# A change to a kernel

A Trainium2 kernel in raw Bass. Each change is traced through the code before it is run; then its result is given, and at the end why.

## The inputs

From the reference program:

~~~python
D_MODEL = 1024
BATCH = 1
SEQ = 512
DEPTH = 2
GRID_W = 64
CTX_LEN = 256
HEAD_DIM = 64
EPS = 1e-6
HG_HEADS = 4
HG_DK = 64
HG_DV = 64
HG_WIDTH = HG_HEADS * HG_DK
HG_CHUNK = 64
SWA_HEADS = 6
SWA_KV_HEADS = 2
SWA_GROUP = SWA_HEADS // SWA_KV_HEADS
SWA_WINDOW = 128
SWA_BLOCK = 128
ROPE_BASE = 10000.0
NAT_HEADS = 6
NAT_ROWS = 8
NAT_COLS = 16
NAT_QCOLS = 16
NAT_SLAB = 32
MIX_WIDTH = HG_WIDTH + SWA_HEADS * HEAD_DIM + NAT_HEADS * HEAD_DIM
PROJ_SPLITS = (HG_WIDTH,) * 5 + (SWA_HEADS * HEAD_DIM, SWA_KV_HEADS * HEAD_DIM, SWA_KV_HEADS * HEAD_DIM) + (NAT_HEADS * HEAD_DIM,) * 3
PROJ_WIDTH = sum(PROJ_SPLITS)
PEER_HEADS = 8
PEER_NKEYS = 128
PEER_EXPERTS = PEER_NKEYS * PEER_NKEYS
PEER_DK = 256
PEER_TOPK = 16
PEER_BLOCK = 128
kernel_name = "hybrid_hgrn2_swa_natten_peer_dit"
_drawn_inputs = setup_inputs
def setup_inputs(seed: int = 0) -> dict:
    key = jax.random.key(seed)
    ks = jax.random.split(key, 19)
    D = D_MODEL
    def n(k, shape, s):
        return jax.random.normal(k, shape, jnp.float32) * s
    return {
        "x": n(ks[0], (BATCH, SEQ, D), 1.0),
        "c": n(ks[1], (BATCH, D), 1.0),
        "ctx": n(ks[2], (BATCH, CTX_LEN, D), 1.0),
        "c_ctx": n(ks[3], (D,), 1.0),
        "w_mod": n(ks[4], (DEPTH, D, 6 * D), 0.5 * D ** -0.5),
        "b_mod": n(ks[5], (DEPTH, 6 * D), 0.01),
        "norm_mix_w": 1.0 + n(ks[6], (DEPTH, D), 0.02),
        "norm_ffn_w": 1.0 + n(ks[7], (DEPTH, D), 0.02),
        "w_in": n(ks[8], (DEPTH, D, PROJ_WIDTH), D ** -0.5),
        "hgrn_lb_logits": n(ks[9], (2, DEPTH, HG_WIDTH), 0.5),
        "hgrn_norm_w": 1.0 + n(ks[10], (DEPTH, HG_WIDTH), 0.02),
        "swa_sink": n(ks[11], (DEPTH, SWA_HEADS), 1.0),
        "nat_rpb": n(ks[12], (DEPTH, NAT_HEADS, 2 * NAT_ROWS - 1, 2 * NAT_COLS - 1), 0.5),
        "w_out": n(ks[13], (DEPTH, MIX_WIDTH, D), MIX_WIDTH ** -0.5),
        "peer_wq": n(ks[14], (DEPTH, D, PEER_HEADS * PEER_DK), D ** -0.5),
        "peer_subkeys": n(ks[15], (DEPTH, PEER_HEADS, 2, PEER_NKEYS, PEER_DK // 2), (PEER_DK // 2) ** -0.5),
        "peer_u": n(ks[16], (DEPTH, PEER_EXPERTS, D), D ** -0.5),
        "peer_v": n(ks[17], (DEPTH, PEER_EXPERTS, D), 0.5),
        "final_norm_w": 1.0 + n(ks[18], (D,), 0.02),
    }
def setup_inputs(seed=0):
    import zlib
    import numpy as np
    out = dict(_drawn_inputs(seed))
    spreads = {}
    factors = {'b_mod': 3.154,
     'norm_mix_w': 6.19,
     'norm_ffn_w': 12.89,
     'hgrn_lb_logits': 6.305,
     'hgrn_norm_w': 7.176,
     'swa_sink': 8.0,
     'nat_rpb': 3.878,
     'final_norm_w': 8.366}
    for name, (base, spread) in spreads.items():
        noise = np.random.default_rng([zlib.crc32(name.encode()), seed]).standard_normal(out[name].shape)
        drawn = base * np.exp(spread * noise) if base else spread * noise
        out[name] = __import__('jax').numpy.asarray(drawn.astype(out[name].dtype))
    for name, factor in factors.items():
        out[name] = (out[name] * factor).astype(out[name].dtype)
    return out
~~~

## The kernel

This version passes the check below. Parts that the changes do not touch are left out, as marked.

~~~python
import numpy as np
import concourse.bass as bass
from concourse import mybir
from contextlib import ExitStack, contextmanager
D = 1024
P = 128
KD = D // P
CTX, SEQ, DEPTH = 256, 512, 2
TOK = CTX + SEQ
NB = TOK // P
CB = CTX // P
GRID_W, GRID_H = 64, SEQ // 64
# ... lines 13 to 15 left out
HEADS, PK, NK, TOPK = 8, 128, 128, 16
TW = 256
SLOTS = 4
TILE_F = KD * TW
MOD_TILES, IN_TILES, OUT_TILES, WQ_TILES = 24, 12, 4, 8
PASS = 2 * P
# ... lines 22 to 31 left out
def first_block(layer):
    return 0 if layer < DEPTH - 1 else CB
def gathered_passes(layer):
    return range(first_block(layer), NB - 2, 2)
def norm_after(layer, f):
    return 11 if f == first_block(layer) else 0
def queries_at(layer, f):
    return norm_after(layer, f) + 4
def gates_at(layer, f):
    return queries_at(layer, f) + (10 if f == first_block(layer) else 12)
def split_rows(layer):
    return layer == DEPTH - 1
def beside_products(layer):
    return [0] if layer < DEPTH - 1 else []
def beside_dense(layer):
# ... lines 47 to 56 stand in the diff
            have = sum(f + lead <= c for f in free)
            at += min(step, have / 2 + 0.5) if have else 0
            due.append(min(total, int(at)) if c < PK - 1 else total)
        return due
    step = total / PK
    while rows_due(step)[PK - 8] < total - 18:
        step += 1 / 64
    due = rows_due(step)
    buf, prev, last = [], [], {}
    for r in range(total):
        c = next(c for c in range(PK) if due[c] > r)
        ready = [j for j, f in enumerate(free) if f + lead <= c]
        j = min(ready, key=lambda j: last.get(j, -1))
        buf.append(j)
        prev.append(last.get(j, -1))
        last[j] = r
    return due, buf, prev
class Chain:
    def __init__(self, eng, sem):
        self.eng, self.sem, self.n, self.term = eng, sem, 0, 0
    def __call__(self, ins):
        ins.then_inc(self.sem, 1)
        self.n += 1
        self.eng.wait_ge(self.sem, self.term + self.n if not isinstance(self.term, int) else self.n + self.term)
# ... lines 81 to 88 left out
def build(nc, d, out):
    with ExitStack() as ctx:
# ... lines 91 to 94 left out
        ring = sb("ring", [P, SLOTS, TILE_F])
# ... lines 96 to 171 left out
        FIRST = 8
# ... lines 173 to 200 left out
        ROWS = 18432
        rows = view(ROWS, FIRST * TW)
# ... lines 203 to 206 left out
        GD = 4
# ... lines 208 to 213 left out
        hP = view(28672, KD, PASS)
# ... lines 215 to 218 left out
        qP = view(0, 8, PASS)
# ... lines 220 to 245 left out
        xrX, xr = xk[:, 0:4], xk[:, 4:6]
        xo = view(24576, 4, D)
# ... lines 248 to 255 stand in the diff
        vX = view(0, NV, D)
        hX = view(30720, SLOTS, PASS)
        yU = view(31744, D)
        vU = [view(o, D) for o in (3584, 4608, 22528, 23552, 0, 1024)]
# ... lines 260 to 263 left out
        def index(o):
            return arena[:, o:o + 2 * P].bitcast(U32).rearrange("p (b k) -> p b k", b=2)
# ... lines 266 to 271 stand in the diff
        gx = nc.dram_tensor("gx", (DEPTH, NB, P, P), F32).ap()
        ix = nc.dram_tensor("ix", (2, P, 2 * P), U32).ap()
        ys = nc.dram_tensor("ys", (P, D), F32).ap()
        PS = [ctx.enter_context(nc.psum_tensor(f"PS{i}", [P, 1024], F32)) for i in range(4)]
        bank = [PS[i // 2][:, 512 * (i % 2):512 * (i % 2) + 512] for i in range(8)]
# ... lines 277 to 308 left out
        def chunks3(ap):
            return ap.rearrange("p (c t) -> p c t", t=P)
# ... lines 311 to 317 stand in the diff
                        if dense is not None and not isinstance(i, int):
# ... lines 319 to 324 stand in the diff
                if base == 0:
                    four(0, True)
                    with sp.Fori(1, count // SLOTS) as i:
                        four(i, False)
                elif dense is None:
                    with sp.Fori(0, count // SLOTS) as i:
                        four(i, False)
                else:
                    four(0, False)
                    with sp.Fori(1, count // SLOTS) as i:
                        four(i, False)
                    sp.wait_ge(s["down_done"], (dense + 1) * PK)
                tally["tiles"] += count
            def tiles(src, first, end):
                for j in range(first, end):
                    n = tally["tiles"]
                    if n >= SLOTS:
                        sp.wait_ge(s["slot_free"], n - SLOTS + 1)
                    sp.dma_start(ring[:, n % SLOTS, :], src[j]).then_inc(w_ready[n % SLOTS], 16)
                    tally["tiles"] += 1
            def products(l, f):
                base, q = tally["tiles"], tally.setdefault("products", 0)
                to = hx[(f - first_block(l)) // 2]
                meet = queries_at(l, f)
                def load(i, sl, queries):
                    sp.wait_ge(s["slot_free"], i * SLOTS + (base + queries + sl - SLOTS + 1))
                    sp.dma_start(ring[:, sl, 0:D], d["experts"][l][bass.ds(i * SLOTS + sl, 1), :, 0:D].rearrange("o p f -> p (o f)")
                                 ).then_inc(w_ready[sl], 16)
                def store(i, sl):
                    sp.wait_ge(s["xgelu_done"], i * SLOTS + (q * PK + sl + 1))
                    sp.dma_start(to[bass.ds(i * (SLOTS * P * PASS) + sl * P * PASS, P * PASS), :]
                                 .rearrange("(p t) o -> p (t o)", t=PASS), hX[:, sl, :]).then_inc(hx_out[sl], 16)
# ... lines 357 to 362 left out
                for j in range(WQ_TILES):
                    sp.wait_ge(s["slot_free"], base + meet * SLOTS + j - SLOTS + 1)
                    sp.dma_start(ring[:, j % SLOTS, :], d["wq"][l][j]).then_inc(w_ready[j % SLOTS], 16)
# ... lines 366 to 373 left out
            for l in range(DEPTH):
# ... lines 375 to 381 left out
                stream(d["wq"][l], WQ_TILES)
                for f in gathered_passes(l):
                    products(l, f)
                sp.wait_ge(s["xhu_done"], tally["products"] * PK)
# ... lines 386 to 392 stand in the diff
            end = staged(pool, t)
            def const(dst, src):
                pool.dma_start(dst, src).then_inc(s["consts_in"], 16)
# ... lines 396 to 398 left out
            for dst, src in ((ident[:, :], d["ident"]), (iota[:, :], d["iota"]), (c0, d["c"]), (lbx, d["lb"])):
                const(dst, src)
# ... lines 401 to 405 left out
            for l in range(DEPTH):
# ... lines 407 to 409 left out
                for dst, src in ((bT, d["bT"][l]), (nw, d["nw"][l]),
# ... lines 411 to 414 left out
                    pool.dma_start(dst, src).then_inc(s["layer_in"], 16)
# ... lines 416 to 448 left out
                for i in range(8):
                    pool.dma_start(d["gates"][l][:, i * TW:(i + 1) * TW], late_row(l, 8 + i)).then_inc(s["gates_out"], 16)
# ... lines 451 to 455 left out
                def bias(h, qb, wait_value):
                    pool.wait_ge(s["bias_used"], wait_value)
                    for r2 in range(2):
                        x0 = NAT_ROWS - 1 - (2 * qb + r2)
                        pool.dma_start(biast[qb % 2][64 * r2:64 * r2 + 64, :],
                                       d["rpb"][l, bass.ds(h, 1), :, x0 * 64:(x0 + 8) * 64].rearrange("o c f -> (o c) f")
                                       ).then_inc(s[f"bias_in{qb % 2}"], 16)
                def masked(h, qb):
                    pool.wait_ge(s[f"bias_in{qb % 2}"], h * 64 + (32 * (qb // 2) + 32 + 16 * nbase))
# ... lines 465 to 502 left out
                def take_activations(n, b, ks):
                    src, at = hx[(b - f0) // 2], eA[:, b % 2]
                    for k in ks:
                        pool.indirect_dma_start(out=aX[n][:, k:k + 1], out_offset=None, in_=src,
                                                in_offset=bass.IndirectOffsetOnAxis(ap=at[:, k:k + 1], axis=0)
                                                ).then_inc(a_in[n][k // 32], 16)
                def take_row(dst, j, at, k):
                    pool.indirect_dma_start(out=dst, out_offset=None,
                                            in_=d["experts"].rearrange("l c p (h f) -> (l c p h) f", h=2),
                                            in_offset=bass.IndirectOffsetOnAxis(ap=at[:, k:k + 1], axis=0)
                                            ).then_inc(v_in[j], 16)
                f0 = first_block(l)
                early = beside_products(l)
                late = beside_dense(l)
                ahead = FEW if early else 0
# ... lines 518 to 523 left out
                for f in gathered_passes(l):
                    second = f > f0
# ... lines 526 to 529 left out
                    for tb in range(2):
                        pool.dma_start(gx[l, f + tb], sels[tb][:, 2, :]).then_inc(s["gx_out"], 16)
# ... lines 532 to 534 left out
                    if not second:
                        products(0)
                        products(1)
                    else:
                        pool.dma_start(ix[0], eB.rearrange("p b k -> p (b k)")).then_inc(s["ix_out"], 16)
                        pool.dma_start(ix[1], vB.rearrange("p b k -> p (b k)")).then_inc(s["ix_out"], 16)
                        pool.dma_start(gX[3], gx[l, f0]).then_inc(s["gx_in"], 16)
# ... lines 542 to 561 stand in the diff
                        pool.wait_ge(s["ix_out"], 32)
                        pool.wait_ge(s["sum_out"], 1)
                        pool.dma_start(ys, yU).then_inc(s["y_out"], 16)
# ... lines 565 to 567 left out
                        pool.wait_ge(hx_out[c], 16 * (q + 1) * PK // SLOTS)
                    pool.wait_ge(s["gx_out"], 32 * (q + 1))
                    end(f"up{l}{f}")
# ... lines 571 to 577 stand in the diff
                        pool.wait_ge(a_in[0][q], 16 * 32)
                    pool.dma_start(eA.rearrange("p b k -> p (b k)"), ix[0]).then_inc(s["ix_in"], 16)
                    pool.dma_start(vC.rearrange("p b k -> p (b k)"), ix[1]).then_inc(s["ix_in"], 16)
                for n, b in enumerate(late):
                    pool.dma_start(gX[n], gx[l, b]).then_inc(s["gx_in"], 16)
# ... lines 583 to 595 stand in the diff
                        m, e = later.pop(0)
                        if (m, e) == (2, 0):
                            pool.wait_ge(s["gfull"], dn * PK + 49)
                        take_activations(m, late[m], [e])
                    if r == due[100]:
                        pool.wait_ge(s["gfull"], dn * PK + 97)
                        for dst, src in ((gbP, d["gates"][l, 0:1, D:2 * D]),
                                         (gbX, d["gates"][l, 1:2, D:2 * D] if f0 < CB else d["fnw"])):
                            pool.dma_start(dst, src.broadcast_to([P, D])).then_inc(s["gate_in"], 16)
# ... lines 605 to 607 left out
                        for i in range(b0 - f0):
# ... lines 609 to 612 left out
                    if prev[r] < 0:
                        pool.wait_ge(s["gfull"], dn * PK + buffers_free(l)[buf[r]])
                    else:
                        pool.wait_ge(s["acc_done"], rows0 + prev[r] + 1)
# ... lines 617 to 650 left out
        def width(kind, j):
# ... lines 652 to 668 left out
        def evacuate(op, item, ps):
            kind, tl, part = item
# ... lines 671 to 691 left out
        def _(pe):
# ... lines 693 to 778 left out
            for l in range(DEPTH):
# ... lines 780 to 801 left out
                with pe.Fori(0, 2) as pr:
                    for dr in range(2):
# ... lines 804 to 848 left out
                        order = [0, 1, 2, 3, 4, 5] if dr == 0 else [1, 0, 5, 4, 3, 2]
# ... lines 850 to 872 left out
                for b in range(NB):
# ... lines 874 to 878 left out
                    src = sqk[:, b, :] if b < CB else rq
# ... lines 880 to 899 left out
                for i, b in enumerate(range(fb, NB)):
# ... lines 901 to 906 left out
                    for tl in range(OUT_TILES):
# ... lines 908 to 910 left out
                        for k in range(KD):
                            mm = pe.matmul(bank[4 + n % 4][:, 0:TW], mixT[:, k, b * P:(b + 1) * P],
                                           slot(tl)[:, k, :], start=(k == 0), stop=(k == KD - 1))
                        mm.then_inc(s["y_done"], 1)
                t["mixb"] = mb + NB - fb
                pe.wait_ge(s["y_done"], n + 1)
# ... lines 917 to 923 stand in the diff
                    with pe.Fori(0, WQ_TILES // SLOTS) as i:
                        def scores_of(h):
                            pe.wait_ge(s["pq_used"], i * 8 + (qb + 2 * h + 2))
                            if h >= 2:
                                pe.wait_ge(s["s_used"], i * 4 + (8 * ps_ + h - 1))
                            for tb in range(2):
                                for o in range(2):
                                    mm = pe.matmul(bank[4 + h % 2][:, (2 * tb + o) * P:(2 * tb + o + 1) * P],
                                                   qP[:, 2 * h + o, tb * P:(tb + 1) * P],
                                                   arena[:, bass.ds(i * (8 * P) + (SUBK + (2 * h + o) * P), P)],
                                                   start=True, stop=True)
                            mm.then_inc(s["s_done"], 1)
                        for sl in range(SLOTS):
                            tile_in(sl, i)
# ... lines 938 to 947 stand in the diff
                                    scores_of(sl - 1)
                            pe.wait_ge(s["pq_done"], i * 8 + (qb + sl * 2 + 2))
                            pe.nop().then_inc(s["slot_free"], 1)
                        scores_of(SLOTS - 1)
                        pe.wait_ge(s["pq_used"], i * 8 + (qb + 8))
                        pe.wait_ge(s["s_done"], i * 4 + (8 * ps_ + 4))
                        pe.wait_ge(s["s_used"], i * 4 + (8 * ps_ + 4))
                    t["pass"] = ps_ + 1
                for f in gathered_passes(l):
                    after, meet = norm_after(l, f), queries_at(l, f)
# ... lines 958 to 966 left out
                    def up_gathered(i, c, queried, first=False):
# ... lines 968 to 970 left out
                        for part, (w, h) in enumerate(((0, 0), (0, 1), (1, 0))):
# ... lines 972 to 974 left out
                            for k in range(KD):
                                mm = pe.matmul(bank[6 + c % 2][:, 0:PASS], u[:, k, :], hS[:, h, k, :],
                                               start=(part == 0 and k == 0), stop=(part == 2 and k == KD - 1))
# ... lines 978 to 980 left out
                    with pe.Fori(1, after + 2) as i:
                        for c in range(SLOTS):
                            up_gathered(i, c, 0)
                    norm(2)
                    with pe.Fori(after + 2, meet) as i:
# ... lines 986 to 992 stand in the diff
                    t["tiles"] = base + PK + WQ_TILES
                    t["products"] = t.get("products", 0) + 1
                    if f + 4 < NB:
                        t["split"] += 1
                    if f + 4 == NB:
                        ps_ = t["pass"] - 1
                        for tb in range(2):
                            pe.wait_ge(s["sel_ready"], 2 * ps_ + tb + 1)
                            for v in range(3):
                                mm = pe.transpose(bank[4 + tb][:, v * P:(v + 1) * P], sels[tb][:, v, :], ident[:, :])
                            mm.then_inc(s["selT_done"], 1)
                    end(f"up{l}{f}")
                for b0 in (NB - 2,):
                    ps_ = t.get("dense", 0)
                    gb = ps_ * (PASS // 4)
                    def gates_of(i, first):
                        for g in range(GD):
                            pe.wait_ge(s["rows_ready"], i * GD + (gb + g + 1))
                            if not first:
                                pe.wait_ge(s["g_used"], i * GD + (gb + g + 1 - GD))
# ... lines 1013 to 1073 left out
        def _(act):
# ... lines 1075 to 1104 left out
            def high_of_h():
                act.wait_ge(s["hT_act"], t["norm"])
                act.wait_ge(s["hT_dve"], t["norm"])
                act.activation(hS[:, 0], hP, ACT.Copy).then_inc(s["h_hi"], 1)
# ... lines 1109 to 1117 left out
            def attention(l, first):
# ... lines 1119 to 1130 left out
                def evac(i):
# ... lines 1132 to 1135 left out
                    act.activation(PT[i % 2][:, 0:w], PS[2][:, 0:w], ACT.Copy).then_inc(s["pt_ready"], 1)
# ... lines 1137 to 1149 left out
            for l in range(DEPTH):
# ... lines 1151 to 1163 left out
                with link.loop(2, 4 if l else 2) as pr:
                    own = slice(fb * P, TOK)
                    for dr in range(2):
                        def n_(per_dir, k):
                            return pr * (2 * per_dir) + (4 * l + dr) * per_dir + k
                        if dr == 0:
                            act.wait_ge(s["hg_qarg"], pr + (2 * l + 1))
                            act.activation(Qh[:, own], Qh[:, own], ACT.Exp).then_inc(s["hg_qexp"], 1)
# ... lines 1172 to 1180 left out
                        def take_late(j):
# ... lines 1182 to 1184 left out
                            act.activation(arena[32 * dr:32 * dr + 2, bass.ds(pr * (2 * D) + at, TW)],
                                           bank[6 + m % 2][0:2, 0:TW], ACT.Copy).then_inc(s["late_taken"], 1)
# ... lines 1187 to 1189 left out
                        for lv in range(LEVELS):
# ... lines 1191 to 1194 left out
                            act.activation(Dl[lv % 2][:, own], Dl[lv % 2][:, own], ACT.Exp).then_inc(s["lv_exp"], 1)
# ... lines 1196 to 1208 left out
                        act.activation(KhT, PS[0][:, 0:TOK], ACT.Copy).then_inc(s["st_kht"], 1)
# ... lines 1210 to 1238 left out
                for i, b in enumerate(range(fb, NB)):
                    act.wait_ge(s["mixT_done"], base + i + 1)
                    act.activation(mixT[:, 0:4, b * P:(b + 1) * P], bank[0].rearrange("p (k t) -> p k t", t=P),
                                   ACT.Copy).then_inc(s["mixT_used"], 1)
                    if i == 3:
                        act.wait_ge(s["x_ready"], base + 2)
# ... lines 1245 to 1251 stand in the diff
                            act.wait_ge(s["s_done"], i * 4 + (8 * ps_ + h + 1))
                            act.activation(arena[:, bass.ds(i * 2048 + (SC + 512 * h), 512)], bank[4 + h % 2], ACT.Copy
# ... lines 1254 to 1260 stand in the diff
                def gates():
                    ps_ = t.get("pass", 0)
# ... lines 1263 to 1267 left out
                norm_columns([fb, fb + 1], 1, hP)
                high_of_h()
                for f in gathered_passes(l):
                    after, meet, weights = norm_after(l, f), queries_at(l, f), gates_at(l, f)
                    if f == fb:
                        queries()
                        t["tiles"] += WQ_TILES
                    xb, x0 = t.get("products", 0) * PK, t["tiles"]
                    def high_gathered(i, c, queried, first=False):
# ... lines 1277 to 1279 left out
                        act.activation(wS[:, 2 * (c % 2), :], ring[:, c % SLOTS, 0:D], ACT.Copy).then_inc(s["xu_hi"], 1)
                    def step_gathered(i, c, queried, first=False, last=False):
# ... lines 1282 to 1286 left out
                        act.activation(hX[:, c, :], bank[6 + c % 2][:, 0:PASS], ACT.Gelu).then_inc(s["xgelu_done"], 1)
# ... lines 1288 to 1290 left out
                    if f == fb:
# ... lines 1292 to 1294 left out
                        gates()
                        with act.Fori(FIRST_GATES, after + 1) as i:
# ... lines 1297 to 1303 left out
                    norm_columns([f + 2, f + 3], 1, hP)
                    with act.Fori(after + 2, meet - 1) as i:
                        for c in range(SLOTS):
# ... lines 1307 to 1313 stand in the diff
                            step_gathered(i, c, WQ_TILES)
                    gates()
                    for c in range(SLOTS):
                        step_gathered(weights, c, WQ_TILES)
                    with act.Fori(weights + 1, PK // SLOTS - 1) as i:
# ... lines 1319 to 1327 left out
                for b0 in (NB - 2,):
                    ps_ = t.get("dense", 0)
                    gb = ps_ * (PASS // 4)
                    def weigh_group(i, g):
                        act.wait_ge(s["one_ready"], i * GD + (gb + g + 1))
                        if g >= 2 or not isinstance(i, int) or i:
                            act.wait_ge(s["one_used"], i * GD + (gb + g - 1))
# ... lines 1335 to 1338 left out
                    def copy_out(i, g):
                        act.wait_ge(s["one_used"], i * GD + (gb + g + 1))
# ... lines 1341 to 1360 left out
                    def v_high(i, c, first=False):
# ... lines 1362 to 1365 left out
                        act.activation(wS[:, 2 * (c % 2), :], ring[:, sl, D:2 * D], ACT.Copy).then_inc(s["v_hi"], 1)
                    def step(i, c, first=False, last=False):
# ... lines 1368 to 1370 left out
                        act.activation(gel[c % 2], bank[c % 2][:, 0:PASS], ACT.Gelu).then_inc(s["gelu_done"], 1)
# ... lines 1372 to 1376 left out
                        act.activation(gS_[:, 2 * (c % 2), :], gel[2 + c % 2], ACT.Copy).then_inc(s["g_hi"], 1)
# ... lines 1378 to 1399 left out
        def _(dve):
# ... lines 1401 to 1408 left out
            def norm_rows(i, src, bufs):
# ... lines 1410 to 1413 left out
                dve.tensor_scalar(bufs[i % 2], src[:, i, :], rs[:, i:i + 1], None, ALU.mult).then_inc(s["xn_ready"], 1)
# ... lines 1415 to 1432 left out
            def low_of_h():
# ... lines 1434 to 1436 left out
                dve.tensor_tensor(hS[:, 1], hP, hS[:, 0].bitcast(F32), ALU.subtract).then_inc(s["h_lo"], 1)
            def project(l, tiles):
                its = items(l, tiles)
                for n, it in enumerate(its):
                    n += t["items"]
                    if n % 2:
                        dve.wait_ge(s["proj_done"], n + 1)
                        evacuate(dve.tensor_copy, it, bank[n % 4]).then_inc(s["ev_dve"], 1)
# ... lines 1445 to 1449 left out
            def attention(l, first, nat_n):
# ... lines 1451 to 1472 left out
                def post(i):
                    (kind, head, j), c = us[i], slice(i % 4, i % 4 + 1)
                    dve.wait_ge(s["exp_done"], first + (i + 1))
                    if kind == "swa":
                        link(dve.tensor_tensor(den[:, c], rsum[:, c], esink[:, c], ALU.add))
                        link(dve.reciprocal(rden[:, c], den[:, c]))
                        col, own = head * 64 + 256, 64 * (head // 3)
                    else:
                        link(dve.reciprocal(rden[:, c], rsum[:, c]))
                        col, own = head * 64 + 256 + 384, 64
# ... lines 1483 to 1494 left out
            def head_lists(h, count):
                low = -3.0e38
                dve.wait_ge(s["s_used"], count)
# ... lines 1498 to 1541 left out
            def positions(hf, count):
# ... lines 1543 to 1591 left out
                dve.wait_ge(s["eq_want"], count)
# ... lines 1593 to 1657 left out
            for l in range(DEPTH):
# ... lines 1659 to 1669 left out
                if l == 0:
                    dve.wait_ge(s["layer_in"], 128)
                    for r in range(2):
                        dve.wait_ge(s["slot_free"], 4 * r + 4)
                        dve.tensor_copy(rows[0:2, r * D:(r + 1) * D], PS[r][0:2, :]).then_inc(s["row_taken"], 1)
# ... lines 1675 to 1693 left out
                with link.loop(2, per) as pr:
                    for dr in range(2):
                        def n_(per_dir, k):
                            return pr * (2 * per_dir) + (4 * l + dr) * per_dir + k
                        def save(way):
                            count = pr * 2 + (4 * l + way + 1)
                            dve.wait_ge(s["st_out"], count)
                            for e in range(2):
                                dst = mix[:, fb:, bass.ds(pr * P + 64 * e, 64)]
                                src = bank[4 + e][:, fb * 64:NB * 64].rearrange("p (c d) -> p c d", d=64)
# ... lines 1704 to 1708 left out
                            dve.wait_ge(s["st_saved"], count)
# ... lines 1710 to 1750 left out
                        def ops(lv):
# ... lines 1752 to 1760 left out
                            for e in range(2):
                                own = slice(64 * e, 64 * e + 64)
# ... lines 1763 to 1765 left out
                        def merge(lv):
# ... lines 1767 to 1770 left out
                            for e in range(2):
                                if lv >= 0:
# ... lines 1773 to 1775 left out
                                    src = PS[lv % 3][:, 0:TOK].rearrange(
                                        "p (c e b h) -> p c e b h", c=NB, e=2, h=1 << lv)[:, fb:, e]
                                else:
                                    dst = Asc[:, e, fb:]
                                    mk = masks[:, dr, LEVELS, :].unsqueeze(1).broadcast_to([P, nb, P])
                                    src = chunks3(PS[1 + e][:, 0:TOK])[:, fb:]
# ... lines 1782 to 1799 left out
                        order = [0, 1, 2, 3, 4, 5] if dr == 0 else [1, 0, 5, 4, 3, 2]
# ... lines 1801 to 1901 left out
                def indices(first):
                    e_to, v_to = (eA, vA) if first else (eB, vB)
# ... lines 1904 to 1908 left out
                    for tb in range(2):
                        dve.tensor_scalar(vF[:, tb], eX[:, tb], 2.0, float(2 * PK * P * l + 1), ALU.mult, ALU.add)
                        last = dve.tensor_scalar(eF[:, tb], eX[:, tb], float(PASS), pcol[:, tb:tb + 1], ALU.mult, ALU.add)
# ... lines 1912 to 1923 stand in the diff
                    used = t.setdefault("v", [0] * NV)
                    used[j] += 1
                    dve.wait_ge(v_in[j], 16 * used[j])
                    total = PS[1][:, :]
                    if k == 0:
                        op = dve.tensor_scalar(total, row, aX[n][:, 0:1], None, ALU.mult)
                    else:
                        dve.wait_ge(s["acc_done"], r)
                        op = dve.scalar_tensor_tensor(out=total, in0=row, scalar=aX[n][:, k:k + 1],
                                                      in1=total, op0=ALU.mult, op1=ALU.add)
                    op.then_inc(s["acc_done"], 1)
                    if k == P - 1:
                        dve.wait_ge(s["acc_done"], r + 1)
                        t["sums"] = t.get("sums", 0) + 1
                        dve.tensor_copy(y, total).then_inc(s["sum_out"], 1)
                        dve.wait_ge(s["sum_out"], t["sums"])
# ... lines 1940 to 1942 left out
                for f in gathered_passes(l):
                    second = f > fb
# ... lines 1945 to 1947 left out
                    norm_at, meet = 4 * norm_after(l, f), 4 * queries_at(l, f)
                    taken = {"from": 0, "steps": 0.0, "rows": 0}
                    def low_gathered(c):
                        dve.wait_ge(s["xu_hi"], xb + c + 1)
                        dve.tensor_tensor(wS[:, 2 * (c % 2) + 1, :], ring[:, c % SLOTS, 0:D], wS[:, 2 * (c % 2), :].bitcast(F32),
                                          ALU.subtract).then_inc(s["slot_free"], 1)
                    def some_steps(steps, c):
                        taken["steps"] += 0.6 if second else 1.0
                        while taken["steps"] >= 1 and taken["from"] <= c:
                            taken["steps"] -= 1
                            taken["from"] = next(steps, 0)
                    def early_row():
                        k = taken["rows"]
# ... lines 1961 to 1967 stand in the diff
                        own = retrieve(t["pass"], 0, 4 * FIRST_GATES + 1)
                        while next(own) >= 0:
                            pass
                        for c in range(norm_at):
                            low_gathered(c)
                            some_steps(own, c)
                        for _ in own:
# ... lines 1975 to 1977 left out
                        taken["from"], taken["steps"] = 0, 0.0
# ... lines 1979 to 1986 left out
                    for i in range(2):
                        norm_columns(i, f + 2 + i, 1, hP)
# ... lines 1989 to 2001 stand in the diff
                    t["pass"] += 1
                    if f + 4 < NB:
                        indices(False)
                    else:
                        for tb in range(2):
                            dve.wait_ge(s["selT_done"], 2 * t.get("dense", 0) + tb + 1)
                            dve.tensor_copy(kT[:, :, tb * P:(tb + 1) * P],
                                            bank[4 + tb][:, 0:384].rearrange("p (v t) -> p v t", v=3))
                    if f + 4 < NB:
                        low_of_h()
                    t["tiles"] += PK + WQ_TILES
                    end(f"up{l}{f}")
# ... lines 2014 to 2021 stand in the diff
                                "p (v t) -> p v t", v=2)[:, :, 0:4]
                            dve.tensor_tensor(ones2[g], iota[:, :].unsqueeze(1).unsqueeze(1).broadcast_to([P, 2, 4, P]),
# ... lines 2024 to 2031 stand in the diff
                    def v_low(c):
                        dve.wait_ge(s["v_hi"], sb_ + c + 1)
# ... lines 2034 to 2041 stand in the diff
                        r = t.get("rows", 0) - r0
                        n, k = order[r]
                        if k % 32 == 0:
                            weigh(n, k // 32, t["gates"])
                        add_row(n, yX[n], vX[:, buf[r], :], buf[r], k)
                    def step(c):
                        now = due[c] - (due[c - 1] if c else 0)
# ... lines 2049 to 2083 left out
                    dve.wait_ge(s["acc_done"], t["rows"])
# ... lines 2085 to 2160 left out
def declare(nc, arrays):
# ... lines 2162 to 2164 left out
    d["gates"] = nc.dram_tensor("gates", (DEPTH, 2, 2 * D), F32).ap()
# ... lines 2166 to 2176 left out
~~~

## The check

Each version is built for the chip and then run in the instruction-level simulator with its race detector on. The run must end, and the outputs must be finite and agree with the reference within bounds. A version can fail by a data race, a semaphore race, a deadlock, NaN or inf, wrong values, a read of memory that it has not written, or a refusal by the build. The simulator fills memory that was never written with NaN and refuses most reads of bytes that still belong to an earlier tile.

## Change 1, to the kernel above

~~~diff
--- before.py
+++ after.py
@@ -47,10 +47,12 @@
     return [b for b in range(first_block(layer), NB - 2) if b not in beside_products(layer)]
 def settled_inside(layer):
     return beside_products(layer) + beside_dense(layer)[:-1]
+def beside_gates(layer):
+    return 24 if beside_products(layer) else 0
 def buffers_free(layer):
     return [4 + 4 * j for j in range(9)]
-def row_plan(blocks, free):
-    lead, total = 2, blocks * P
+def row_plan(blocks, free, taken):
+    lead, total = 2, blocks * P - taken
     def rows_due(step):
         at, due = 0.0, []
         for c in range(PK):
@@ -248,8 +250,9 @@
         gbX = view(22528, D)
         NV = 9
         FIRST_GATES = 7
-        FEW = 64
-        SECOND_HALF = 68
+        FEW = 88
+        LEAD = 12
+        SECOND_HALF = 76
         EARLY = 24
         BUILT = 64
         yX = [view(j * D, D) for j in (9, 10, 11, 13)]
@@ -266,6 +269,8 @@
         eA, vA, eB, vB, vC = index(KEPT), index(KEPT + 256), index(34048), index(34304), index(34304)
         aX = [view(KEPT + 512, P), view(33792, P), view(12288, P), view(33792, P)]
         gX = [view(33920, P), view(34048, P), view(34176, P), view(33920, P)]
+        vG = [ring[:, 2, 0:D], ring[:, 2, D:2 * D], ring[:, 3, 0:D]]
+        gG = ring[:, 3, D:D + P]
         pcol = small[:, 80:82]
         pint = small[:, 82:84].bitcast(U32)
         hx = [nc.dram_tensor(f"hx{i}", (PK * P * PASS, 1), F32).ap() for i in range(2)]
@@ -311,7 +316,7 @@
         @block.sync
         def _(sp):
             tally = {"tiles": 0}
-            def stream(src, count, width=TILE_F, dense=None):
+            def stream(src, count, width=TILE_F, dense=None, rows=0):
                 base = tally["tiles"]
                 def four(i, first):
                     for sl in range(SLOTS):
@@ -319,6 +324,8 @@
                             sp.wait_ge(s["down_done"], i * SLOTS + (dense * PK + sl - SLOTS + 1))
                         elif not first:
                             sp.wait_ge(s["slot_free"], i * SLOTS + (base + sl - SLOTS + 1))
+                        if rows and sl == 2 and isinstance(i, int):
+                            sp.wait_ge(s["acc_done"], rows)
                         sp.dma_start(ring[:, sl, 0:width],
                                      src[bass.ds(i * SLOTS + sl, 1), :, 0:width].rearrange("o p f -> p (o f)")
                                      ).then_inc(w_ready[sl], 16)
@@ -386,7 +393,7 @@
                 sp.wait_ge(s["hT_act"], NB * (l + 1) + 2 * sum((NB - first_block(m)) // 2 for m in range(l + 1)))
                 sp.wait_ge(s["hT_dve"], NB * (l + 1) + 2 * sum((NB - first_block(m)) // 2 for m in range(l + 1)))
                 sp.dma_start(hS[:, 0].bitcast(F32), hP).then_inc(s["h_in"], 16)
-                stream(d["experts"][l], PK, dense=l)
+                stream(d["experts"][l], PK, dense=l, rows=P + beside_gates(l) if beside_gates(l) else 0)
         @block.gpsimd
         def _(pool):
             t = {}
@@ -542,20 +549,27 @@
                         rows0 = t.get("rows", 0)
                         take_activations(3, f0, range(32))
                         pool.wait_ge(s["xn_ready"], t["normed"])
+                        for r in range(LEAD):
+                            if r >= 4:
+                                pool.wait_ge(s["acc_done"], rows0 + r - 3)
+                            take_row(vU[r % 4], r % 4, vA[:, 0], r)
                         for n in range(16):
                             if n == 13:
                                 products(0)
                             pool.wait_ge(s["pq_done"], 16 * t["pass"] + n + 1)
                             take_activations(3, f0, range(32 + 2 * n, 34 + 2 * n))
                         pool.wait_ge(s["s_done"], 8 * (t["pass"] + 1))
-                        for r in range(P):
+                        for r in range(LEAD, P):
                             if r == SECOND_HALF:
                                 products(1)
-                            if r >= len(vU):
+                            j = (r - LEAD) % len(vU)
+                            if r >= LEAD + len(vU):
                                 pool.wait_ge(s["acc_done"], rows0 + r - len(vU) + 1)
-                            take_row(vU[r % len(vU)], r % len(vU), vA[:, 0], r)
-                            if r < P - 64:
-                                take_activations(3, f0, [r + 64])
+                            elif j < 4:
+                                pool.wait_ge(s["acc_done"], rows0 + LEAD - 4 + j + 1)
+                            take_row(vU[j], j, vA[:, 0], r)
+                            if r - LEAD < P - 64:
+                                take_activations(3, f0, [r - LEAD + 64])
                             if r >= P - FEW:
                                 take_activations(0, f0 + 1, [r - (P - FEW)])
                         t["rows"] = rows0 + P
@@ -571,7 +585,20 @@
                 b0 = NB - 2
                 dn = t.get("dense", 0)
                 built = min(P, ahead + BUILT)
-                take_activations(0, late[0], range(ahead, built))
+                beside = beside_gates(l)
+                if beside:
+                    pool.dma_start(gG, gx[l, late[0]]).then_inc(s["gx_in"], 16)
+                    rows0, taken = t.get("rows", 0), ahead
+                    for r in range(beside):
+                        if r >= len(vG):
+                            pool.wait_ge(s["acc_done"], rows0 + r - len(vG) + 1)
+                        take_row(vG[r % len(vG)], r % len(vG), vA[:, 1], r)
+                        upto = ahead + (r + 1) * (built - ahead) // beside
+                        take_activations(0, late[0], range(taken, upto))
+                        taken = upto
+                    t["rows"] = rows0 + beside
+                else:
+                    take_activations(0, late[0], range(ahead, built))
                 end(f"gbuild{l}{b0}")
                 if early:
                     for q in range(4):
@@ -583,13 +610,13 @@
                 if early:
                     pool.wait_ge(s["ix_in"], 32)
                 v_at = {b: (vC if early and b >= f0 + 2 else vA)[:, b % 2] for b in late}
-                due, buf, prev = row_plan(len(late), buffers_free(l))
+                due, buf, prev = row_plan(len(late), buffers_free(l), beside)
                 rest = [(n, k) for n in range(len(late)) for k in range(built if n == 0 else 0, P)]
                 head = 16 if not early else 0
                 for n, k in rest[:head]:
                     take_activations(n, late[n], [k])
                 later = rest[head:]
-                order = [(b, k) for b in late for k in range(P)]
+                order = [(b, k) for b in late for k in range(P)][beside:]
                 rows0 = t.get("rows", 0)
                 for r, (b, k) in enumerate(order):
                     while later and len(rest) - len(later) <= head + r * (len(rest) - head) // (len(order) - 56):
@@ -917,7 +944,7 @@
                 pe.nop().then_inc(s["slot_free"], 4)
                 t["tiles"] += 4
                 t["y"] = base + OUT_TILES * (NB - fb)
-                def queries():
+                def queries(nq=4):
                     ps_ = t.get("pass", 0)
                     qb = 16 * ps_
                     pe.wait_ge(s["sub_in"], 16 * (l + 1))
@@ -938,10 +965,10 @@
                             w = ring[:, sl, :].rearrange("p (m k c) -> p m k c", m=2, k=KD)
                             for m in range(2):
                                 n = sl * 2 + m
-                                if n >= 4:
-                                    pe.wait_ge(s["pq_used"], i * 8 + (qb + n - 3))
+                                if n >= nq:
+                                    pe.wait_ge(s["pq_used"], i * 8 + (qb + n - nq + 1))
                                 for k in range(KD):
-                                    mm = pe.matmul(bank[n % 4][:, 0:PASS], w[:, m, k, :], hP[:, k, :],
+                                    mm = pe.matmul(bank[n % nq][:, 0:PASS], w[:, m, k, :], hP[:, k, :],
                                                    start=(k == 0), stop=(k == KD - 1))
                                 mm.then_inc(s["pq_done"], 1)
                                 if sl and m == 0:
@@ -986,7 +1013,7 @@
                         for c in range(SLOTS):
                             up_gathered(i, c, 0)
                     t["tiles"] = base + meet * SLOTS
-                    queries()
+                    queries(2 if f > fb else 4)
                     with pe.Fori(meet, PK // SLOTS) as i:
                         for c in range(SLOTS):
                             up_gathered(i, c, WQ_TILES)
@@ -1245,7 +1272,7 @@
                         norm_scales([fb, fb + 1], xw[:, fb:fb + 2], xp)
                 t["mixb"] = base + NB - fb
                 t["tiles"] += (FIRST if l == 0 else 0) + LATE[l] + IN_TILES + OUT_TILES
-                def queries():
+                def queries(nq=4):
                     ps_ = t.get("pass", 0)
                     with act.Fori(0, 2) as i:
                         def take_scores(h):
@@ -1254,7 +1281,7 @@
                                            ).then_inc(s["s_used"], 1)
                         for n in range(8):
                             act.wait_ge(s["pq_done"], i * 8 + (16 * ps_ + n + 1))
-                            act.activation(qP[:, n, :], bank[n % 4][:, 0:PASS], ACT.Copy).then_inc(s["pq_used"], 1)
+                            act.activation(qP[:, n, :], bank[n % nq][:, 0:PASS], ACT.Copy).then_inc(s["pq_used"], 1)
                             if n >= 2 and n % 2 == 0:
                                 take_scores(n // 2 - 1)
                         take_scores(3)
@@ -1307,7 +1334,7 @@
                             step_gathered(i, c, 0)
                     for c in range(SLOTS):
                         step_gathered(meet - 1, c, 0, last=(c == SLOTS - 1))
-                    queries()
+                    queries(2 if f > fb else 4)
                     high_gathered(meet, 0, WQ_TILES)
                     with act.Fori(meet, weights) as i:
                         for c in range(SLOTS):
@@ -1912,12 +1939,12 @@
                     link(last)
                     dve.tensor_copy(e_to, eF)
                     dve.tensor_copy(v_to, vF)
-                def weigh(n, q, loads):
+                def weigh(n, q, loads, gates=None):
                     t[f"taken{n}"] = t.get(f"taken{n}", 0) + (q == 0)
                     dve.wait_ge(a_in[n][q], 16 * 32 * t[f"taken{n}"])
                     dve.wait_ge(s["gx_in"], 16 * loads)
                     part = slice(32 * q, 32 * q + 32)
-                    link(dve.tensor_tensor(aX[n][:, part], aX[n][:, part], gX[n][:, part], ALU.mult))
+                    link(dve.tensor_tensor(aX[n][:, part], aX[n][:, part], (gX[n] if gates is None else gates)[:, part], ALU.mult))
                 def add_row(n, y, row, j, k):
                     r = t.get("rows", 0)
                     t["rows"] = r + 1
@@ -1961,7 +1988,8 @@
                         taken["rows"] = k + 1
                         if k % 32 == 0:
                             weigh(3, k // 32, t["gates"])
-                        add_row(3, yU, vU[k % len(vU)], k % len(vU), k)
+                        j = k % 4 if k < LEAD else (k - LEAD) % len(vU)
+                        add_row(3, yU, vU[j], j, k)
                     if second:
                         t["gates"] = t.get("gates", 0) + 1
                     if not second:
@@ -1989,13 +2017,16 @@
                     t["norm"] += 2
                     for c in range(norm_at + 9, meet):
                         low_gathered(c)
+                    if second:
+                        while taken["rows"] < LEAD:
+                            early_row()
                     steps = retrieve(t["pass"], 32 * (q + 1), 4 * gates_at(l, f) + 1)
                     while next(steps) >= 0:
                         pass
                     for c in range(meet, PK):
                         low_gathered(c)
                         some_steps(steps, c)
-                        while second and taken["rows"] < min(P, (c - meet - 1) * P // (PK - 4 - meet)):
+                        while second and taken["rows"] < min(P, LEAD + (c - meet - 1) * (P - LEAD) // (PK - 4 - meet)):
                             early_row()
                     for _ in steps:
                         pass
@@ -2014,8 +2045,19 @@
                 for b0 in (NB - 2,):
                     ps_ = t.get("dense", 0)
                     gb = ps_ * (PASS // 4)
+                    beside = beside_gates(l)
+                    own = {"rows": 0}
+                    def row_beside():
+                        k = own["rows"]
+                        own["rows"] = k + 1
+                        if k == 0:
+                            t["gates"] = t.get("gates", 0) + 1
+                            weigh(0, 0, t["gates"], gG)
+                        add_row(0, None, vG[k % len(vG)], k % len(vG), k)
                     def one_hots(i, first):
                         for g in range(GD):
+                            while isinstance(i, int) and own["rows"] < min(beside, (GD * i + g - 8) * beside // 44):
+                                row_beside()
                             if not first:
                                 dve.wait_ge(s["one_used"], i * GD + (gb + g + 1 - GD))
                             at = arena[:, bass.ds(i * (4 * GD) + (KT0 + 4 * g), 2 * PASS)].rearrange(
@@ -2024,8 +2066,13 @@
                                               at.unsqueeze(3).broadcast_to([P, 2, 4, P]), ALU.is_equal
                                               ).then_inc(s["one_ready"], 1)
                     one_hots(0, True)
-                    with dve.Fori(1, PASS // (4 * GD)) as i:
-                        one_hots(i, False)
+                    if beside:
+                        for i in range(1, PASS // (4 * GD)):
+                            one_hots(i, False)
+                    else:
+                        with dve.Fori(1, PASS // (4 * GD)) as i:
+                            one_hots(i, False)
+                    assert own["rows"] == beside
                     end(f"gbuild{l}{b0}")
                     cb = ps_ * PK
                     sb_ = sum(split_rows(m) for m in range(l)) * PK
@@ -2034,8 +2081,8 @@
                         dve.tensor_tensor(wS[:, 2 * (c % 2) + 1, :], ring[:, c % SLOTS, D:2 * D],
                                           wS[:, 2 * (c % 2), :].bitcast(F32), ALU.subtract).then_inc(s["slot_free"], 1)
                     late = beside_dense(l)
-                    due, buf, prev = row_plan(len(late), buffers_free(l))
-                    order = [(n, k) for n in range(len(late)) for k in range(P)]
+                    due, buf, prev = row_plan(len(late), buffers_free(l), beside)
+                    order = [(n, k) for n in range(len(late)) for k in range(P)][beside:]
                     r0 = t.get("rows", 0)
                     t["gates"] = t.get("gates", 0) + len(late)
                     def next_row():
~~~

### Trace

1. Hunks in order.
   - Plan: adds `beside_gates` (24 or 0); `row_plan` takes `taken`.
   - Constants: FEW 88, LEAD 12, SECOND_HALF 76.
   - New ring views: `vG` (slots 2, 3) and `gG` (slot 3).
   - SP: `stream` gains `rows`, an `acc_done` wait at slot 2.
   - Pool, second gathered pass: 12 lead rows over `vU[0..3]`, then six buffers.
   - Pool, gate build: gate load into `gG`, 24 rows through `vG`, activations spread between them. The dense order drops 24 rows.
   - PE and ACT: `queries(nq)` uses two PSUM banks when `f > fb`.
   - DVE: `weigh` takes a gate operand, lead rows run before `retrieve`, 24 rows run among the one-hots, and the dense order is shortened.

2. Layer values. Layer 0 has first block 0, passes f = 0 and 2, early [0], and `late` [1, 2, 3]. Layer 1 has the single pass f = 2, early [] and `late` [2, 3]. So `beside` is 24 for layer 0 and 0 for layer 1. `second` rows exist only in layer 0.

3. Lead buffers. Pool rows 0..3 use `vU[0..3]`. Row 4 waits for `acc_done` rows0+1, which means row 0 is consumed; row 11 waits for rows0+8, meaning row 7. DVE picks `j = k % 4 if k < LEAD`, the same map. Row 12 (j=0) waits rows0+9, so row 8 is done; row 15 waits rows0+12. Rows 16 and 17 use j=4, 5, new buffers. Row 18 waits rows0+13, meaning row 12, the last user of j=0. Each `v_in[j]` count follows the same sequence on both engines.

4. Do the lead rows overwrite query operands? `vU[4]`, `vU[5]` are at 0 and 1024, inside `qP = view(0, 8, PASS)` (0..2047). They are first written at row 16, after `pool.wait_ge(s["s_done"], 8 * (t["pass"] + 1))`. The lead uses 3584..5631 and 22528..24575, clear of `qP`, of `hP` (28672..30719) and of `hX`. Scores were already live beside these rows earlier. SUBK and the normalised row buffers have left-out addresses, so overlap there is undecided. The `xn_ready` wait stands ahead of the lead.

5. PSUM in the lead. `total = PS[1]` is banks 2 and 3. DVE now accumulates there while queries run, so `bank[n % 4]` would collide under the Trainium skill's PSUM page (two engines in one bank and quadrant). With `queries(2 if f > fb else 4)` on both engines, projections stay in banks 0 and 1, scores in 4 and 5, `up_gathered` in 6 and 7. The preceding norm transposes: DVE reaches the lead after `low_gathered(meet-1)`, which waits for an ACT `xu_hi` issued behind ACT's `norm_columns`. That orders them.

6. Two-bank handshake. n=2 waits `pq_used` ≥ qb+1, so item 0 has left bank 0; n=3 waits qb+2. PE then issues scores 0 behind n=2 with `pq_used` ≥ 2. ACT copies n=0, 1, 2, then takes scores 0, which PE has issued. n=4 needs three copies, and the third precedes ACT's score wait. Scores 1 need four copies; ACT does n=3 after scores 0. n=7 needs qb+6, reached before scores 3. At i=1, the closing wait for i*8+qb+8 frees both banks. No cycle appears.

7. Does the lead block DVE for ever? Its `weigh(3, 0)` needs activations 0..31, issued before `xn_ready`, and the `gX[3]` load. All twelve rows are issued before Pool's first `pq_done` wait, gated only by `acc_done`. Norm completion precedes the lead on DVE. This closes.

8. Pass rows. meet=16: DVE's target at c=16 is 12-2=10, below 12; c=18 gives 13; c=127 gives min(128, 12+118)=128. Activations 64..127 go out at r=12..75, so k=96 finds its quarter issued. `products(1)` moves to r=76, wanted at c=78 against 75 for r=68 formerly: later, so more retrieval has run. FEW=88 issues activations at r=40..127, numbers 0..87.

9. Gate-build activations. built=min(128,152)=128. `upto` is 89 at r=0, 108 at r=11, 128 at r=23: indices 88..127 once each. Each `a_in[0][q]` gets 32 loads, matching the 16*32 wait. `late[0]` is block 1, so `vA[:, 1]` is the right index column.

10. Ring reuse. `vG` and `gG` occupy slot 2 and floats 0..1151 of slot 3, with no overlap among them. Could the dense prefetch land there? `four(0, False)` reaches sl=2 with integer i and waits `acc_done` ≥ 128+24=152; sl=3 follows on the same issuing queue. That count means all 24 rows and the gate read are complete. Slots 0 and 1 are untouched. The earlier gathered tiles used these slots; DVE's `slot_free` increments and the `end(f"up...")` stage stand between. The body of `staged` is left out.

11. Gate semaphore. gx_in is 16 for `gX[3]`, 32 for `gG`. DVE increments `t["gates"]` and waits 32; the three later loads come after Pool's gbuild stage and DVE then waits 80. `taken0` becomes 1 at the beside `weigh`, so k=32, 64, 96 still wait for 512. Layer 1 starts it at 2.

12. One-hot interleave. Row targets are (4i+g-8)*24//44: negative at i=0, 1 at index 10, 24 at index 52. The last index is 63, so `assert own["rows"] == beside` holds; layer 1 has min(0, ...) = 0. The rows' own waits are only between Pool's loads and DVE, though DVE first passes its `one_used` waits in `one_hots`, and Pool waits r-2 before reusing a `vG` slot. No one-hot wait is needed by Pool in the printed lines.

13. PSUM in the gate build. Rows 0..23 fill banks 2 and 3 while PE builds gates. The gate matmul banks (after line 1013) are left out, so neither a collision nor safety can be shown. k=0 writes the total, and row 24 continues it in the dense stage; the printed dense Gelu uses banks 0 and 1.

14. Dense plan. Total 384-24=360; both engines call `row_plan` with `beside`. Capacity gives about 40 rows by c=25, then roughly 3.2 a step, so due[120] reaches 342. Pool meets (2,0) at r=152 and waits `gfull` 49; DVE needs row 152 near c=60, a margin of about twelve steps. Block 2 begins at r=104 with 87 of its activations issued; block 3 at r=232 with 195 of 256. Row 328 (its k=96) has all, complete at 304. due[100] is near 279, within range. `order[beside:]` starts at (0,24), so k=0 is not repeated. Lines 605 to 612 and 2049 to 2083, which may key on row numbers, are left out.

15. Operands: the row reads are SBUF ring views with one PSUM input, legal for VectorE; indirect loads target SBUF.

16. Weighing. Every printed handshake closes. The riskiest new access is the `vG`/`gG` use of ring slots, closed by `sp.wait_ge(s["acc_done"], rows)`; next is PS[1] beside the gate build, whose banks are unseen. The forecast is a pass, with the remaining doubt on a data race in those unseen banks or addresses.

Verdict before the run: it passes the check (chance of passing: 75 in 100).

### Result

The version passed the check. It also gave the right result on a Trainium2 chip.

## Why change 1 passed

A near version failed with a data race:

~~~text
PsumBankConflict: PSUM bank conflict (core 0): PE WRITE(PS1) and the earlier DVE WRITE(PS1) both use PSUM bank 2, partitions 0-31, and nothing orders them: the earlier instruction is DVE instruction #1840 and engine PE is only synchronized with DVE instructions through #1834.
[cut]
~~~

From that version to this one:

~~~diff
--- before.py
+++ after.py
@@ -945,5 +945,5 @@
                 t["tiles"] += 4
                 t["y"] = base + OUT_TILES * (NB - fb)
-                def queries():
+                def queries(nq=4):
                     ps_ = t.get("pass", 0)
                     qb = 16 * ps_
@@ -966,8 +966,8 @@
                             for m in range(2):
                                 n = sl * 2 + m
-                                if n >= 4:
-                                    pe.wait_ge(s["pq_used"], i * 8 + (qb + n - 3))
+                                if n >= nq:
+                                    pe.wait_ge(s["pq_used"], i * 8 + (qb + n - nq + 1))
                                 for k in range(KD):
-                                    mm = pe.matmul(bank[n % 4][:, 0:PASS], w[:, m, k, :], hP[:, k, :],
+                                    mm = pe.matmul(bank[n % nq][:, 0:PASS], w[:, m, k, :], hP[:, k, :],
                                                    start=(k == 0), stop=(k == KD - 1))
                                 mm.then_inc(s["pq_done"], 1)
@@ -1014,5 +1014,5 @@
                             up_gathered(i, c, 0)
                     t["tiles"] = base + meet * SLOTS
-                    queries()
+                    queries(2 if f > fb else 4)
                     with pe.Fori(meet, PK // SLOTS) as i:
                         for c in range(SLOTS):
@@ -1273,5 +1273,5 @@
                 t["mixb"] = base + NB - fb
                 t["tiles"] += (FIRST if l == 0 else 0) + LATE[l] + IN_TILES + OUT_TILES
-                def queries():
+                def queries(nq=4):
                     ps_ = t.get("pass", 0)
                     with act.Fori(0, 2) as i:
@@ -1282,5 +1282,5 @@
                         for n in range(8):
                             act.wait_ge(s["pq_done"], i * 8 + (16 * ps_ + n + 1))
-                            act.activation(qP[:, n, :], bank[n % 4][:, 0:PASS], ACT.Copy).then_inc(s["pq_used"], 1)
+                            act.activation(qP[:, n, :], bank[n % nq][:, 0:PASS], ACT.Copy).then_inc(s["pq_used"], 1)
                             if n >= 2 and n % 2 == 0:
                                 take_scores(n // 2 - 1)
@@ -1335,5 +1335,5 @@
                     for c in range(SLOTS):
                         step_gathered(meet - 1, c, 0, last=(c == SLOTS - 1))
-                    queries()
+                    queries(2 if f > fb else 4)
                     high_gathered(meet, 0, WQ_TILES)
                     with act.Fori(meet, weights) as i:
~~~

The change makes DVE run 12 rows before `retrieve`, so `total = PS[1][:, :]` (banks 2 and 3) is written while the second pass's query projections may still run. In the kernel before the change, Pool issued no row until `pool.wait_ge(s["s_done"], 8 * (t["pass"] + 1))`, which kept the sums behind the projections. The lead rows come before that wait.

`queries(2 if f > fb else 4)` on both PE and ACT closes the gap. Projections then use `bank[n % nq]`, banks 0 and 1, with scores in banks 4 and 5. The wait `i * 8 + (qb + n - nq + 1)` makes n=2 wait for the copy of n=0 before reusing bank 0.

The near version kept `bank[n % 4]`, so n=2 and n=3 wrote banks 2 and 3. Its message names PE WRITE(PS1) in bank 2 after DVE instruction #1840, with PE ordered only through #1834. The pair is likely a query matmul and a lead-row write. The only differing lines are these bank and wait lines, and they remove it.

The deciding rule is in the Trainium skill's PSUM page: two engines may not touch one bank and quadrant at once. The message reports the same conflict and the missing order.

The trace in hindsight. The forecast was right. Step 5 decided it: DVE accumulates in banks 2 and 3 during the second pass's queries, and `nq=2` moves the projections off them. Step 6 tested the tighter handshake correctly.

Step 8 is false in "against 75 for r=68 formerly". The old target at c=75 is 58*128//108 = 68, which covers rows 0 to 67 only, so row 68 is taken at c=76. The 78 for row 76 holds.

Steps 4, 10 and 13 rested partly on left-out lines: SUBK addresses, the body of `staged`, and the gate-build banks. The simulator pass settles those doubts for the checker. The correct chip result agrees, without showing the unseen addresses.

To carry over. When accumulation in a PSUM tensor is moved earlier on one engine, list every bank that other engines still read or write in that window. If a rotation is narrowed to avoid them, check that producer bank, consumer bank and reuse wait all take the new count.
